# A change to a kernel

A Trainium2 kernel in Tile. Each change is traced through the code before it is run; then its result is given, and at the end why.

## The inputs

From the reference program:

~~~python
D_MODEL = 1024
BATCH = 1
SEQ = 2048
DEPTH = 1
N_HEADS = 16
HEAD_DIM = D_MODEL // N_HEADS
N_MIXERS = 2
CHUNK = 64
LEFT_CHUNKS = 8
BAND = (LEFT_CHUNKS + 1) * CHUNK
REL_CLIP = 128
N_REL = (CHUNK - 1) + REL_CLIP + 1
Q_BLOCK = 128
D_FF = int(math.ceil(D_MODEL * 8 / 3 / 256) * 256)
N_A_LAYERS = (DEPTH + N_MIXERS - 1) // N_MIXERS
RMS_EPS = 1e-6
kernel_name = "hybrid_chunkattn_stickbreak_trunk"
_drawn_inputs = setup_inputs
def setup_inputs(seed: int = 0) -> dict:
    key = jax.random.key(seed)
    ks = jax.random.split(key, 12)
    d, f = D_MODEL, D_FF
    nrm = lambda k, shape, fan: jax.random.normal(k, shape, jnp.float32) * (fan ** -0.5)
    gain = lambda k: 1.0 + 0.02 * jax.random.normal(k, (DEPTH, d), jnp.float32)
    return {
        "x": jax.random.normal(ks[0], (BATCH, SEQ, d), jnp.float32),
        "g_pre_mix": gain(ks[1]),
        "g_post_mix": gain(ks[2]),
        "w_qkv": nrm(ks[3], (DEPTH, d, 3 * d), d),
        "w_o": nrm(ks[4], (DEPTH, d, d), d),
        "rel_bias": 0.5 * jax.random.normal(ks[5], (N_A_LAYERS, N_HEADS, N_REL), jnp.float32),
        "g_pre_ffn": gain(ks[6]),
        "g_post_ffn": gain(ks[7]),
        "w_gate": nrm(ks[8], (DEPTH, d, f), d),
        "w_up": nrm(ks[9], (DEPTH, d, f), d),
        "w_down": nrm(ks[10], (DEPTH, f, d), f),
    }
def setup_inputs(seed=0):
    import zlib
    import numpy as np
    out = dict(_drawn_inputs(seed))
    spreads = {}
    factors = {'g_post_mix': 3.414, 'g_pre_ffn': 3.305, 'g_post_ffn': 4.957}
    for name, (base, spread) in spreads.items():
        noise = np.random.default_rng([zlib.crc32(name.encode()), seed]).standard_normal(out[name].shape)
        drawn = base * np.exp(spread * noise) if base else spread * noise
        out[name] = __import__('jax').numpy.asarray(drawn.astype(out[name].dtype))
    for name, factor in factors.items():
        out[name] = (out[name] * factor).astype(out[name].dtype)
    return out
~~~

## The kernel

This version passes the check below.

~~~python
from contextlib import ExitStack
import concourse.bass as bass
import concourse.tile as tile
from concourse import mybir
from concourse._compat import with_exitstack
from concourse.masks import make_identity
F32 = mybir.dt.float32
F32R = mybir.dt.float32r
AF = mybir.ActivationFunctionType
ALU = mybir.AluOpType
PSUM = bass.MemoryType.PSUM
DRAM = bass.MemoryType.DRAM
P = 128
D = 1024
SEQ = 2048
NH = 16
NPAIR = NH // 2
DFF = 2816
KT = D // P
HALF = 512
GROUP = 2 * HALF
NG = SEQ // GROUP
NF = DFF // P
LEFT = 4
N_REL = 192
EXT = 768
EPS = 1e-6
BIG = 1.0e38
C512 = 0.216
C256 = 0.110
QK_COST = 2 * KT * 3 * C512
V_COST = 4 * KT * 3 * C256
@with_exitstack
def trunk(
    ctx: ExitStack,
    tc: tile.TileContext,
    x: bass.AP,
    gains: bass.AP,
    w_a: bass.AP,
    w_o: bass.AP,
    rel_bias: bass.AP,
    w_gu: bass.AP,
    w_d: bass.AP,
    out: bass.AP,
):
    nc = tc.nc
    pe, act, dve, pool, sp = nc.tensor, nc.scalar, nc.vector, nc.gpsimd, nc.sync
    const = ctx.enter_context(tc.tile_pool(name="const", bufs=1))
    dram = ctx.enter_context(tc.tile_pool(name="dram", bufs=1, space=DRAM))
    wp = ctx.enter_context(tc.tile_pool(name="wp", bufs=2))
    hp = ctx.enter_context(tc.tile_pool(name="hp", bufs=2))
    xp = ctx.enter_context(tc.tile_pool(name="xp", bufs=2))
    ps = ctx.enter_context(tc.tile_pool(name="ps", bufs=2, space=PSUM))
    ident = const.tile([P, P], F32, name="ident")
    make_identity(nc, ident)
    neg_half = const.tile([P, 1], F32, name="neg_half")
    dve.memset(neg_half, -0.5)
    ones = const.tile([P, 1], F32, name="ones")
    dve.memset(ones, 1.0)
    gt = const.tile([P, 4, KT], F32, name="gt")
    sp.dma_start(gt, gains)
    PRE_MIX, POST_MIX, PRE_FFN, POST_FFN = range(4)
    x1_d = [dram.tile([P, KT, HALF], F32, name=f"x1_{i}") for i in range(2 * NG)]
    attn_d = [[dram.tile([P, HALF], F32, name=f"attn_{p}_{i}") for p in range(NPAIR)] for i in range(2 * NG)]
    khist_d = [[dram.tile([P, 2, HALF], F32, name=f"kh_{p}_{g}") for p in range(NPAIR)] for g in range(NG - 1)]
    vhist_d = [[dram.tile([P, 4, 256], F32, name=f"vh_{j}_{g}") for j in range(NPAIR // 2)] for g in range(NG - 1)]
    n_bounce = [0]
    ext_d = dram.tile([NH, EXT], F32, name="ext_d")
    with tc.tile_pool(name="extp", bufs=1) as extp:
        ext = extp.tile([NH, EXT], F32, name="ext")
        dve.memset(ext, 0.0)
        sp.dma_start(ext[:, 64 : 64 + N_REL], rel_bias)
        dve.tensor_copy(
            ext[:, 64 + N_REL :],
            ext[:, 63 + N_REL : 64 + N_REL].to_broadcast([NH, EXT - 64 - N_REL]),
        )
        sp.dma_start(ext_d, ext)
    plan = []
    for g in range(NG):
        plan += [w_a[n] for n in range(3 * NPAIR // 2)]
        plan += [w_o[c] for c in range(4)] * 2
    for g in range(NG):
        for c in range(NF // 2):
            plan += [w_gu[2 * c], w_gu[2 * c + 1], w_d[c]]
    ready = []
    def fetch():
        n = len(ready)
        if n == len(plan):
            return
        hi = wp.tile([P, 2048], F32R, tag="whi", name=f"whi_{n}")
        lo = wp.tile([P, 2048], F32R, tag="wlo", name=f"wlo_{n}")
        for c in range(2):
            s = slice(c * 1024, c * 1024 + 1024)
            raw = wp.tile([P, 1024], F32, tag="raw", name=f"raw_{n}_{c}", bufs=1)
            sp.dma_start(raw, plan[n][:, s])
            act.activation(hi[:, s], raw, AF.Copy)
            dve.tensor_tensor(lo[:, s], raw, hi[:, s].bitcast(F32), op=ALU.subtract)
        ready.append((hi, lo))
    taken = [0]
    def take(kk, ahead=True):
        n = taken[0]
        taken[0] += 1
        if len(ready) == n:
            fetch()
        if ahead:
            fetch()
        return tuple(w.rearrange("p (k c) -> p k c", k=kk) for w in ready[n])
    def products(pt, a_hi, a_lo, b_hi, b_lo, first, last):
        pe.matmul(pt, a_hi, b_hi, start=first, stop=False)
        pe.matmul(pt, a_hi, b_lo, start=False, stop=False)
        pe.matmul(pt, a_lo, b_hi, start=False, stop=last)
    def scratch(name):
        return xp.tile([P, 640], F32, tag="sc", name=name, bufs=4)
    def add_square(src, total, first, eng):
        if first:
            act.activation(total, src, AF.Square)
            return
        sq = scratch("sq")[:, :HALF]
        act.activation(sq, src, AF.Square)
        eng.tensor_tensor(total, total, sq, op=ALU.add)
    def rstd_rows(total, dst):
        pt = ps.tile([P, 4, P], F32, tag="mm", name="pssq")
        for b in range(4):
            pe.transpose(pt[:, b, :], total[:, b * P : b * P + P], ident)
        m = const.tile([P, 4], F32, tag="ms", name="ms", bufs=2)
        dve.reduce_sum(m, pt, axis=mybir.AxisListType.X)
        dve.tensor_scalar(m, m, 1.0 / D, EPS, op0=ALU.mult, op1=ALU.add)
        r = const.tile([P, 4], F32, tag="rs", name="rs", bufs=2)
        pool.tensor_tensor(r, m, neg_half.to_broadcast([P, 4]), op=ALU.pow)
        d = dram.tile([4, P], F32, name=f"rstd_{n_bounce[0]}")
        n_bounce[0] += 1
        sp.dma_start(d.rearrange("b t -> t b"), r)
        e = d[0:1, 0:1]
        sp.dma_start(dst, bass.AP(tensor=e.tensor, offset=e.offset, ap=[[0, P], [1, HALF]]))
    class Prep:
        def __init__(self, src, gain):
            self.src, self.gain = src, gain
        def load(self, eng=None):
            t = xp.tile([P, 10 * HALF], F32, tag="big", name="prep", bufs=1)
            self.t = t.rearrange("p (k c) -> p k c", k=10)
            for k in range(KT):
                sp.dma_start(self.t[:, k, :], self.src[:, k, :])
                add_square(self.t[:, k, :], self.t[:, 8, :], k == 0, eng or pool)
        def rstd(self):
            rstd_rows(self.t[:, 8, :], self.t[:, 9, :])
        def write(self, name):
            ht = hp.tile([P, 2, KT, HALF], F32R, tag="ht", name=name)
            for k in range(KT):
                h = self.t[:, k, :]
                dve.scalar_tensor_tensor(
                    h, h, gt[:, self.gain, k : k + 1], self.t[:, 9, :], op0=ALU.mult, op1=ALU.mult
                )
                act.activation(ht[:, 0, k, :], h, AF.Copy)
                dve.tensor_tensor(ht[:, 1, k, :], h, ht[:, 0, k, :].bitcast(F32), op=ALU.subtract)
            return ht
    class Post:
        def __init__(self, y, nrm, gain, res, dst):
            self.y, self.gain, self.res, self.dst = y, gain, res, dst
            self.total = nrm
        def square(self, dt, src, eng=None):
            add_square(src, self.total, dt == 0, eng or pool)
        def rstd(self):
            rstd_rows(self.total, self.total)
        def write(self, eng=None):
            for dt in range(KT):
                y = self.y[dt]
                io = xp.tile([P, HALF], F32, tag="io", name="res", bufs=3)
                sp.dma_start(io, self.res[:, dt, :])
                dve.scalar_tensor_tensor(
                    y, y, gt[:, self.gain, dt : dt + 1], self.total, op0=ALU.mult, op1=ALU.mult
                )
                (eng or pool).tensor_tensor(io, io, y, op=ALU.add)
                sp.dma_start(self.dst[:, dt, :], io)
    heads = (slice(0, 64), slice(64, 128))
    phase = {}
    hts = {}
    ats = {}
    qs, ks, vs, bias = {}, {}, {}, {}
    def bias_tile(h):
        t = phase["ap"].tile([P, 640], F32, tag="bias", name=f"bias{h}", bufs=3)
        e = ext_d[h : h + 1, 0:1]
        sp.dma_start(t, bass.AP(tensor=e.tensor, offset=e.offset, ap=[[1, P], [1, 640]]))
        pool.memset(t[0:64, 0:64], -BIG)
        pool.memset(t[64:128, 576:640], -BIG)
        return t
    def v_job(g, s, j, whi, wlo):
        ap, ht = phase["ap"], hts[s]
        if s == 0 and g > 0:
            v = ap.tile([P, 4, 256], F32, tag="v", name=f"vh_{g}_{j}", bufs=5)
            sp.dma_start(v, vhist_d[g - 1][j])
            vs[g, -1, j] = v
        v = ap.tile([P, 4, 256], F32, tag="v", name=f"v_{g}_{s}_{j}", bufs=5)
        for t2 in range(2):
            pt = ps.tile([P, 2, 256], F32, tag="mm", name="pv_")
            for u in range(2):
                c = slice((2 * t2 + u) * P, (2 * t2 + u) * P + P)
                for k in range(KT):
                    products(
                        pt[:, u, :], ht[:, 0, k, c], ht[:, 1, k, c], whi[:, k, :], wlo[:, k, :],
                        k == 0, k == KT - 1,
                    )
                    yield 3 * C256
            act.activation(v[:, 2 * t2 : 2 * t2 + 2, :], pt, AF.Copy)
        vs[g, s, j] = v
        if s == 1 and g + 1 < NG:
            sp.dma_start(vhist_d[g][j], v)
    def qk_job(g, s, p, whi, wlo, middle=None, end=None):
        ap, ht = phase["ap"], hts[s]
        q = ap.tile([P, 4, HALF], F32R, tag="q", name=f"q_{g}_{s}_{p}", bufs=2)
        here = slice((s + 1) * HALF, (s + 2) * HALF)
        a, b = heads
        for which in range(2):
            pt = ps.tile([P, HALF], F32, tag="mm", name="pqk")
            c = slice(which * P, which * P + P)
            for k in range(KT):
                products(
                    pt, whi[:, k, c], wlo[:, k, c], ht[:, 0, k, :], ht[:, 1, k, :], k == 0, k == KT - 1
                )
                yield 3 * C512
                if which == 0 and k == KT // 2 and middle:
                    middle()
            if which == 0:
                for h, own in enumerate(heads):
                    act.activation(q[a, h, :], pt[own, :], AF.Copy, scale=0.125)
                    dve.scalar_tensor_tensor(
                        q[a, 2 + h, :], pt[own, :], 0.125, q[a, h, :].bitcast(F32),
                        op0=ALU.mult, op1=ALU.subtract,
                    )
                    act.activation(q[b, h, :], pt[own, :], AF.Copy, scale=0.125)
            else:
                if end:
                    end()
                if s == 0:
                    kk = ap.tile([P, 2, 3 * HALF], F32R, tag="k", name=f"k_{g}_{p}", bufs=2)
                    ks[g, p] = kk
                    if g > 0:
                        sp.dma_start(kk[:, :, 0:HALF].bitcast(F32), khist_d[g - 1][p])
                kk = ks[g, p]
                for h, own in enumerate(heads):
                    act.activation(kk[a, h, here], pt[own, :], AF.Copy)
                    dve.tensor_tensor(
                        kk[b, h, here], pt[own, :], kk[a, h, here].bitcast(F32), op=ALU.subtract
                    )
        qs[g, s, p] = q
        if s == 1 and g + 1 < NG:
            sp.dma_start(khist_d[g][p], kk[:, :, here].bitcast(F32))
    class Attend:
        def __init__(self, g, s, p):
            self.g, self.s, self.p = g, s, p
            self.prev = (g, s) != (0, 0)
            self.sc = {}
            self.pT = None
        def blocks(self, ib):
            if not self.prev:
                return [(r, r) for r in range(ib + 1)]
            return [(r, 4 - ib + r if r <= ib else r - 1 - ib) for r in range(5)]
        def scores(self, ib):
            g, s, p = self.g, self.s, self.p
            ap = phase["ap"]
            if (g, p, "bias") not in bias:
                bias[g, p, "bias"] = [bias_tile(2 * p + h) for h in range(2)]
            q, kk = qs[g, s, p], ks[g, p]
            low, cols = heads[0], slice(ib * P, ib * P + P)
            if self.prev:
                n, k0 = 640, s * HALF + ib * P
                cuts = [(P, 512, 768), (768, 1024, 1408)]
            else:
                n, k0 = (ib + 1) * P, HALF
                cuts = [(0, n), (512, 512 + n)]
            st = phase["psa"].tile([P, 3 * HALF], F32, tag="S", name="st", bufs=1)
            for h in range(2):
                c0 = cuts[h][0]
                for a, b in zip(cuts[h][:-1], cuts[h][1:]):
                    key = slice(k0 + a - c0, k0 + b - c0)
                    pe.matmul(st[:, a:b], q[:, h, cols], kk[:, h, key], start=True, stop=False)
                    pe.matmul(st[:, a:b], q[low, 2 + h, cols], kk[low, h, key], start=False, stop=True)
            for h in range(2):
                c0 = cuts[h][0]
                sc = scratch("sc")
                nmax = ap.tile([P, 1], F32, tag="nmax", name="nmax", bufs=4)
                rows = ap.tile([P, 2], F32, tag="rows", name="rows", bufs=4)
                t = bias[g, p, "bias"][h]
                rev = t[:, n - 1 :: -1] if n == 640 else t[:, 0:n][:, ::-1]
                dve.tensor_tensor_reduce(
                    out=sc[:, :n], in0=st[:, c0 : c0 + n], in1=rev, scale=-1.0, scalar=3.0e38,
                    op0=ALU.add, op1=ALU.min, accum_out=nmax,
                )
                act.activation(
                    sc[:, :n], sc[:, :n], AF.Exp, bias=nmax, scale=-1.0, accum_out=rows[:, 0:1]
                )
                dve.reciprocal(rows[:, 1:2], rows[:, 0:1])
                pool.tensor_scalar(
                    sc[:, :n], sc[:, :n], rows[:, 1:2], 1.0, op0=ALU.mult, op1=ALU.mult
                )
                self.sc[ib, h] = sc
        def transposed(self, ib, fill):
            if self.pT is None:
                t = xp.tile([P, 10 * HALF], F32, tag="big", name="pT", bufs=1)
                self.pT = t.rearrange("p (h r q) -> p h r q", h=2, r=5)
            cols = slice(ib * P, ib * P + P)
            sc = [self.sc.pop((ib, h)) for h in range(2)]
            blocks = self.blocks(ib)
            for h in range(2):
                part = blocks[:4]
                tt = phase["psa"].tile([P, 4, P], F32, tag="tt", name="tt", bufs=2)
                for u, (r, b) in enumerate(part):
                    pe.transpose(tt[:, u, :], sc[h][:, b * P : b * P + P], ident)
                dst = self.pT[:, h, 0 : len(part), cols]
                if h == 0:
                    dve.tensor_copy(dst, tt[:, : len(part), :])
                else:
                    act.activation(dst, tt[:, : len(part), :], AF.Copy)
            fill()
            if self.prev:
                r, b = blocks[4]
                tt = phase["psa"].tile([P, 4, P], F32, tag="tt", name="tt", bufs=2)
                for h in range(2):
                    pe.transpose(tt[:, h, :], sc[h][:, b * P : b * P + P], ident)
                dve.tensor_copy(self.pT[:, :, 4, cols], tt[:, 0:2, :])
        def output(self):
            g, s, p = self.g, self.s, self.p
            j = p // 2
            cur = vs[g, s, j]
            before = (vs[g, 0, j] if s else vs.get((g, -1, j))) if self.prev else None
            terms = [(0, cur, 0, 0, HALF)]
            for r in range(1, 5 if self.prev else 4):
                if self.prev:
                    terms.append((r, before, r - 1, 0, r * P))
                if r < 4:
                    terms.append((r, cur, r, r * P, HALF))
            po = phase["psa"].tile([P, HALF], F32, tag="po", name="po", bufs=1)
            for n, (r, v, kb, c0, c1) in enumerate(terms):
                for h in range(2):
                    c = (p % 2) * P + h * 64
                    pe.matmul(
                        po[heads[h], c0:c1], v[:, kb, c : c + 64], self.pT[:, h, r, c0:c1],
                        start=n == 0, stop=n == len(terms) - 1,
                    )
            if p < NPAIR - 1:
                ot = xp.tile([P, HALF], F32, tag="io", name="ot", bufs=3)
                dve.tensor_copy(ot, po)
                sp.dma_start(attn_d[2 * g + s][p], ot)
            else:
                at = ats[g, s]
                act.activation(at[:, 0, p, :], po, AF.Copy)
                dve.tensor_tensor(at[:, 1, p, :], po, at[:, 0, p, :].bitcast(F32), op=ALU.subtract)
            said.add(("pv", g, s, p))
    def gather(g, s):
        at = hp.tile([P, 2, KT, HALF], F32R, tag="ht", name=f"at_{g}_{s}")
        for p in range(NPAIR - 1):
            a = xp.tile([P, HALF], F32, tag="io", name="al", bufs=3)
            sp.dma_start(a, attn_d[2 * g + s][p])
            act.activation(at[:, 0, p, :], a, AF.Copy)
            dve.tensor_tensor(at[:, 1, p, :], a, at[:, 0, p, :].bitcast(F32), op=ALU.subtract)
        ats[g, s] = at
    def o_half(g, s, at_step):
        while (g, s) not in ats:
            yield None
        at = ats[g, s]
        ap = phase["ap"]
        if s == 0:
            ys = [ap.tile([P, 2, HALF], F32, tag="v", name=f"y_{c}", bufs=5) for c in range(5)]
            y = [ys[n // 2][:, n % 2, :] for n in range(10)]
        else:
            ys = [
                ap.tile([P, 6 * HALF], F32, tag="k", name=f"y_{c}", bufs=2).rearrange("p (k c) -> p k c", k=6)
                for c in range(2)
            ]
            y = [ys[n // 6][:, n % 6, :] for n in range(10)]
        i = 2 * g + s
        post = Post(y[:KT], y[8], POST_MIX, x[i], x1_d[i])
        for dt in range(KT):
            if dt % 2 == 0:
                whi, wlo = take(KT)
            if dt in at_step:
                at_step[dt]()
            pt = ps.tile([P, HALF], F32, tag="mm", name="py")
            c = slice((dt % 2) * P, (dt % 2) * P + P)
            for k in range(KT):
                while k == KT - 1 and ("pv", g, s, NPAIR - 1) not in said:
                    yield None
                products(
                    pt, whi[:, k, c], wlo[:, k, c], at[:, 0, k, :], at[:, 1, k, :], k == 0, k == KT - 1
                )
                yield 3 * C512
            act.activation(y[dt], pt, AF.Copy)
            post.square(dt, pt)
        posts[g, s] = post
    def gate_up(f, s, whi, wlo, middle=None, end=None):
        pts = []
        for which in range(2):
            pt = ps.tile([P, HALF], F32, tag="mm", name="pgu")
            c = slice(which * P, which * P + P)
            for k in range(KT):
                products(
                    pt, whi[:, k, c], wlo[:, k, c], hts[s][:, 0, k, :], hts[s][:, 1, k, :],
                    k == 0, k == KT - 1,
                )
                yield 3 * C512
                if which == 0 and k == KT // 2 and middle:
                    middle()
            pts.append(pt)
        if end:
            end()
        fp = phase["fp"]
        if f % 2 == 0 and s == 0:
            phase["a_hi"] = fp.tile([P, 2, GROUP], F32R, tag="ahi", name=f"ahi_{f}", bufs=2)
            phase["a_lo"] = fp.tile([P, 2, GROUP], F32R, tag="alo", name=f"alo_{f}", bufs=2)
        a_hi, a_lo = phase["a_hi"], phase["a_lo"]
        a = scratch("a")[:, :HALF]
        act.activation(a, pts[0], AF.Silu)
        dve.tensor_tensor(a, a, pts[1], op=ALU.mult)
        cols = slice(s * HALF, s * HALF + HALF)
        act.activation(a_hi[:, f % 2, cols], a, AF.Copy)
        dve.tensor_tensor(a_lo[:, f % 2, cols], a, a_hi[:, f % 2, cols].bitcast(F32), op=ALU.subtract)
    def down(c, whi, wlo, accs, posts=None, at_step=None):
        a_hi, a_lo = phase["a_hi"], phase["a_lo"]
        for n in range(2 * KT):
            s, dt = (n // KT, n % KT) if posts else (n % 2, n // 2)
            if at_step and n in at_step:
                at_step[n]()
            cols = slice(s * HALF, s * HALF + HALF)
            d = slice(dt * P, dt * P + P)
            pt = phase["psf"].tile([P, HALF], F32, tag="pd", name="pd", bufs=6)
            for k in range(2):
                products(
                    pt, whi[:, k, d], wlo[:, k, d], a_hi[:, k, cols], a_lo[:, k, cols], k == 0, k == 1
                )
            yield 6 * C512
            acc = accs[dt][:, cols]
            if c == 0:
                dve.tensor_copy(acc, pt)
            else:
                dve.tensor_tensor(acc, pt, acc, op=ALU.add)
            if posts:
                posts[s].square(dt, acc, dve)
    def run(*steps):
        def go():
            for f in steps:
                f()
        return go
    def dense():
        preps = [Prep(x[s], PRE_MIX) for s in range(2)]
        preps[0].load(dve)
        fetch()
        preps[0].rstd()
        hts[0] = preps[0].write("h_0_0")
        preps[1].load(dve)
        def write(n, name):
            def go():
                hts[n] = preps[n].write(name)
            return go
        for g in range(NG):
            for p in range(NPAIR):
                qw = take(KT, ahead=p > 0)
                if p == 0:
                    vw = take(KT, ahead=False)
                    steps = (preps[1].rstd,), (write(1, f"h_{g}_1"),)
                    if g > 0:
                        last = posts[g - 1, 1]
                        steps = (last.rstd, preps[1].rstd), (last.write, write(1, f"h_{g}_1"))
                    yield from qk_job(g, 0, 0, *qw, middle=run(*steps[0]), end=run(*steps[1]))
                    said.add(("qk", g, 0, 0))
                    yield from v_job(g, 0, 0, *vw)
                    yield from qk_job(g, 1, 0, *qw)
                    said.add(("qk", g, 1, 0))
                    fetch()
                    yield from v_job(g, 1, 0, *vw)
                    continue
                for s in range(2):
                    yield from qk_job(g, s, p, *qw)
                    said.add(("qk", g, s, p))
                if p % 2 == 0:
                    vw = take(KT)
                    for s in range(2):
                        yield from v_job(g, s, p // 2, *vw)
            yield from o_half(g, 0, {})
            n = 2 * (g + 1)
            preps = (
                [Prep(x[n + s], PRE_MIX) for s in range(2)]
                if g + 1 < NG
                else [Prep(x1_d[s], PRE_FFN) for s in range(2)]
            )
            yield from o_half(
                g, 1,
                {
                    1: posts[g, 0].rstd, 2: posts[g, 0].write, 3: preps[0].load, 5: preps[0].rstd,
                    6: write(0, f"h_{g + 1}_0"), 7: preps[1].load,
                },
            )
        for g in range(NG):
            accs = None
            for c in range(NF // 2):
                last = c == NF // 2 - 1
                for f in (2 * c, 2 * c + 1):
                    w = take(KT)
                    hooks = [{}, {}]
                    if f == 0 and g == 0:
                        post = posts[NG - 1, 1]
                        hooks[0] = dict(
                            middle=run(post.rstd, preps[1].rstd),
                            end=run(post.write, write(1, "h2_0_1"), close_attention),
                        )
                    elif f == 0:
                        post = posts["f", g - 1, 1]
                        hooks[0] = dict(middle=post.rstd, end=run(post.write))
                    elif g + 1 < NG and f == NF - 2:
                        preps = [Prep(x1_d[2 * (g + 1) + s], PRE_FFN) for s in range(2)]
                        hooks[0] = dict(middle=preps[0].load)
                        hooks[1] = dict(end=preps[0].rstd)
                    elif g + 1 < NG and f == NF - 1:
                        hooks[0] = dict(end=write(0, f"h2_{g + 1}_0"))
                        hooks[1] = dict(end=preps[1].load)
                    for s in range(2):
                        yield from gate_up(f, s, *w, **hooks[s])
                if accs is None:
                    accs = [
                        phase["fp"].tile([P, GROUP], F32, tag=f"acc{dt}", name=f"acc_{g}_{dt}", bufs=1)
                        for dt in range(KT)
                    ]
                w = take(2)
                if not last:
                    yield from down(c, *w, accs)
                    continue
                mine = []
                for s in range(2):
                    nrm = phase["fp"].tile([P, HALF], F32, tag="nrm", name=f"nrm_{g}_{s}", bufs=2)
                    cols = slice(s * HALF, s * HALF + HALF)
                    mine.append(
                        Post(
                            [a[:, cols] for a in accs], nrm,
                            POST_FFN, x1_d[2 * g + s], out[2 * g + s],
                        )
                    )
                    posts["f", g, s] = mine[-1]
                steps = {10: mine[0].rstd, 12: mine[0].write}
                if g + 1 < NG:
                    steps[6] = preps[1].rstd
                    steps[8] = write(1, f"h2_{g + 1}_1")
                yield from down(c, *w, accs, mine, steps)
        end = posts["f", NG - 1, 1]
        end.rstd()
        end.write(dve)
    def open_ffn():
        phase["fp"] = stack_f.enter_context(tc.tile_pool(name="fp", bufs=2))
        phase["psf"] = stack_f.enter_context(tc.tile_pool(name="psf", bufs=2, space=PSUM))
    def close_attention():
        stack_a.close()
        open_ffn()
    said = set()
    posts = {}
    stack_a, stack_f = ExitStack(), ExitStack()
    ctx.enter_context(tc.manual_schedule(engines={mybir.EngineType.PE}))
    phase["ap"] = stack_a.enter_context(tc.tile_pool(name="ap", bufs=2))
    phase["psa"] = stack_a.enter_context(tc.tile_pool(name="psa", bufs=2, space=PSUM))
    work = dense()
    spent = [0.0]
    owed = [0.0]
    def fill(t):
        owed[0] += t
        while owed[0] > 0:
            c = next(work)
            if c is None:
                owed[0] = 0.0
                return
            spent[0] += c
            owed[0] -= c
    def until(key):
        while key not in said:
            c = next(work)
            assert c is not None, key
            spent[0] += c
            owed[0] -= c
    for g in range(NG):
        until(("qk", g, 0, 0))
        spent[0] = owed[0] = 0.0
        jobs = [Attend(g, i % 2, i // 2) for i in range(2 * NPAIR)]
        due, total = [], 0.0
        for p in range(NPAIR):
            seq = []
            if p == 0:
                seq = [("v", 0), ("qk", 1), ("v", 1)]
            else:
                seq = [("qk", 0), ("qk", 1)] + ([("v", 0), ("v", 1)] if p % 2 == 0 else [])
            for kind, s in seq:
                total += QK_COST if kind == "qk" else V_COST
                i = 2 * p + s
                due.append((4 * i - 1.4 if kind == "qk" else 4 * i + 4, total))
        slots = 8 * NPAIR
        for t in range(-1, slots):
            left = [(c - spent[0]) / max(d - t, 0.5) for d, c in due if c > spent[0]]
            rate = max(left + [3.8])
            if t + 1 < slots:
                job = jobs[(t + 1) // 4]
                until(("qk", g, job.s, job.p))
                job.scores((t + 1) % 4)
            fill(0.25 * rate)
            if t > 0 and t % 4 == 0:
                jobs[t // 4 - 1].output()
                i = t // 4 - 1
                fill(0.2 * rate)
            else:
                fill(0.2 * rate)
            if t >= 0:
                jobs[t // 4].transposed(t % 4, lambda: fill(0.15 * rate))
            fill(0.4 * rate)
            for s in range(2):
                if (g, s) not in ats and ("qk", g, s, NPAIR - 1) in said and ("pv", g, s, NPAIR - 2) in said:
                    gather(g, s)
        fill(2.0)
        jobs[-1].output()
    for c in work:
        pass
    stack_f.close()
_INS = ["x", "gains", "w_a", "w_o", "rel_bias", "w_gu", "w_d"]
def _layout(inputs):
    import numpy as np
    a = {k: np.asarray(v) for k, v in inputs.items()}
    def rows(w):
        return np.transpose(w.reshape(-1, P, w.shape[1]), (1, 0, 2))
    wqkv, wo, wg, wu, wd = (rows(a[n][0]) for n in ("w_qkv", "w_o", "w_gate", "w_up", "w_down"))
    slabs = []
    for p in range(NPAIR):
        slabs.append(
            np.concatenate([wqkv[:, :, P * p : P * p + P], wqkv[:, :, D + P * p : D + P * p + P]], axis=2)
        )
        if p % 2 == 0:
            c = 2 * D + P * p
            slabs.append(wqkv[:, :, c : c + 256])
    gu = [
        np.concatenate([wg[:, :, P * f : P * f + P], wu[:, :, P * f : P * f + P]], axis=2) for f in range(NF)
    ]
    gains = np.stack([a[n][0] for n in ("g_pre_mix", "g_post_mix", "g_pre_ffn", "g_post_ffn")])
    return {
        "x": np.transpose(a["x"].reshape(SEQ // HALF, HALF, KT, P), (0, 3, 2, 1)),
        "gains": np.transpose(gains.reshape(4, KT, P), (2, 0, 1)),
        "w_a": np.stack([s.reshape(P, 2048) for s in slabs]),
        "w_o": np.stack([wo[:, :, 256 * c : 256 * c + 256].reshape(P, 2048) for c in range(4)]),
        "rel_bias": a["rel_bias"].reshape(NH, N_REL),
        "w_gu": np.stack([s.reshape(P, 2048) for s in gu]),
        "w_d": np.stack([wd[:, 2 * c : 2 * c + 2, :].reshape(P, 2048) for c in range(NF // 2)]),
    }
def kernel(**inputs):
    import numpy as np
    import concourse.bacc as bacc
    from concourse.bass_utils import run_bass_kernel_spmd
    nc = bacc.Bacc("TRN2", target_bir_lowering=False, num_devices=1)
    arrays, args = {}, []
    laid = _layout(inputs)
    for name in _INS:
        v = np.ascontiguousarray(laid[name])
        arrays[f"in_{name}"] = v
        args.append(nc.dram_tensor(f"in_{name}", v.shape, mybir.dt.from_np(v.dtype), kind="ExternalInput").ap())
    out = nc.dram_tensor("out_dram", (SEQ // HALF, P, KT, HALF), F32, kind="ExternalOutput").ap()
    with tile.TileContext(nc) as tc:
        trunk(tc, *args, out)
    r = run_bass_kernel_spmd(nc, [arrays], core_ids=[0])
    y = r.results[0]["out_dram"]
    return np.ascontiguousarray(np.transpose(y, (0, 3, 2, 1))).reshape(1, SEQ, D)
~~~

## The check

Each version is built for the chip and then run in the instruction-level simulator with its race detector on. The run must end, and the outputs must be finite and agree with the reference within bounds. A version can fail by a data race, a semaphore race, a deadlock, NaN or inf, wrong values, a read of memory that it has not written, or a refusal by the build. The simulator fills memory that was never written with NaN and refuses most reads of bytes that still belong to an earlier tile. Tile gives a tile its slot at its first write; tiles of one tag take their slots in the order in which the code first writes them, while other ready work may be reordered; a deadlock over slots is found when the kernel is built. The race detector takes semaphore waits and drains, with what follows from them, as order. Queue order serves between TensorE's matmuls and transposes, except in the row-tile case below; on another engine it does not order a compute instruction's write after an earlier compute instruction's read, whatever the distance. It also counts as data races, when nothing orders them, two engines on one PSUM bank and 32-partition quadrant, reads included; two matmuls from different row tiles of one tiling mode into one bank and quadrant; and two Pool instructions in which different Q7 cores both read or both write the same 16 partitions, the cores being counted from each operand's start partition. A wait on an engine's compute instruction covers its earlier compute instructions. Most reads of SBUF or PSUM bytes last written under another tensor's name are refused, padding included.

## Change 1, to the kernel above

~~~diff
--- before.py
+++ after.py
@@ -55,7 +55,7 @@
     make_identity(nc, ident)
     neg_half = const.tile([P, 1], F32, name="neg_half")
     dve.memset(neg_half, -0.5)
-    ones = const.tile([P, 1], F32, name="ones")
+    ones = const.tile([P, P], F32, name="ones")
     dve.memset(ones, 1.0)
     gt = const.tile([P, 4, KT], F32, name="gt")
     sp.dma_start(gt, gains)
@@ -118,7 +118,7 @@
         sq = scratch("sq")[:, :HALF]
         act.activation(sq, src, AF.Square)
         eng.tensor_tensor(total, total, sq, op=ALU.add)
-    def rstd_rows(total, dst):
+    def rstd_rows(total, dst, near=False):
         pt = ps.tile([P, 4, P], F32, tag="mm", name="pssq")
         for b in range(4):
             pe.transpose(pt[:, b, :], total[:, b * P : b * P + P], ident)
@@ -127,6 +127,14 @@
         dve.tensor_scalar(m, m, 1.0 / D, EPS, op0=ALU.mult, op1=ALU.add)
         r = const.tile([P, 4], F32, tag="rs", name="rs", bufs=2)
         pool.tensor_tensor(r, m, neg_half.to_broadcast([P, 4]), op=ALU.pow)
+        if near:
+            diag = scratch("diag")[:, :HALF].rearrange("p (b t) -> p b t", b=4)
+            pt = ps.tile([P, 4, P], F32, tag="mm", name="prs")
+            for b in range(4):
+                dve.tensor_scalar(diag[:, b, :], ident, r[:, b : b + 1], 1.0, op0=ALU.mult, op1=ALU.mult)
+                pe.matmul(pt[:, b, :], ones, diag[:, b, :], start=True, stop=True)
+            act.activation(dst, pt.rearrange("p b t -> p (b t)"), AF.Copy)
+            return
         d = dram.tile([4, P], F32, name=f"rstd_{n_bounce[0]}")
         n_bounce[0] += 1
         sp.dma_start(d.rearrange("b t -> t b"), r)
@@ -141,15 +149,18 @@
             for k in range(KT):
                 sp.dma_start(self.t[:, k, :], self.src[:, k, :])
                 add_square(self.t[:, k, :], self.t[:, 8, :], k == 0, eng or pool)
-        def rstd(self):
-            rstd_rows(self.t[:, 8, :], self.t[:, 9, :])
-        def write(self, name):
-            ht = hp.tile([P, 2, KT, HALF], F32R, tag="ht", name=name)
+        def rstd(self, near=False):
+            rstd_rows(self.t[:, 8, :], self.t[:, 9, :], near)
+        def norm(self):
             for k in range(KT):
                 h = self.t[:, k, :]
                 dve.scalar_tensor_tensor(
                     h, h, gt[:, self.gain, k : k + 1], self.t[:, 9, :], op0=ALU.mult, op1=ALU.mult
                 )
+        def split(self, name):
+            ht = hp.tile([P, 2, KT, HALF], F32R, tag="ht", name=name)
+            for k in range(KT):
+                h = self.t[:, k, :]
                 act.activation(ht[:, 0, k, :], h, AF.Copy)
                 dve.tensor_tensor(ht[:, 1, k, :], h, ht[:, 0, k, :].bitcast(F32), op=ALU.subtract)
             return ht
@@ -159,8 +170,8 @@
             self.total = nrm
         def square(self, dt, src, eng=None):
             add_square(src, self.total, dt == 0, eng or pool)
-        def rstd(self):
-            rstd_rows(self.total, self.total)
+        def rstd(self, near=False):
+            rstd_rows(self.total, self.total, near)
         def write(self, eng=None):
             for dt in range(KT):
                 y = self.y[dt]
@@ -204,7 +215,9 @@
         vs[g, s, j] = v
         if s == 1 and g + 1 < NG:
             sp.dma_start(vhist_d[g][j], v)
-    def qk_job(g, s, p, whi, wlo, middle=None, end=None):
+    def qk_job(g, s, p, whi, wlo, start=None, middle=None, end=None):
+        if start:
+            start()
         ap, ht = phase["ap"], hts[s]
         q = ap.tile([P, 4, HALF], F32R, tag="q", name=f"q_{g}_{s}_{p}", bufs=2)
         here = slice((s + 1) * HALF, (s + 2) * HALF)
@@ -219,17 +232,16 @@
                 yield 3 * C512
                 if which == 0 and k == KT // 2 and middle:
                     middle()
+            if which == 1 and end:
+                end()
+            t = xp.tile([P, HALF], F32, tag="io", name="t", bufs=3)
+            act.activation(t, pt, AF.Copy, scale=(0.125, 1.0)[which])
             if which == 0:
                 for h, own in enumerate(heads):
-                    act.activation(q[a, h, :], pt[own, :], AF.Copy, scale=0.125)
-                    dve.scalar_tensor_tensor(
-                        q[a, 2 + h, :], pt[own, :], 0.125, q[a, h, :].bitcast(F32),
-                        op0=ALU.mult, op1=ALU.subtract,
-                    )
-                    act.activation(q[b, h, :], pt[own, :], AF.Copy, scale=0.125)
+                    act.activation(q[a, h, :], t[own, :], AF.Copy)
+                    dve.tensor_tensor(q[a, 2 + h, :], t[own, :], q[a, h, :].bitcast(F32), op=ALU.subtract)
+                    pool.tensor_scalar(q[b, h, :], t[own, :], 1.0, 1.0, op0=ALU.mult, op1=ALU.mult)
             else:
-                if end:
-                    end()
                 if s == 0:
                     kk = ap.tile([P, 2, 3 * HALF], F32R, tag="k", name=f"k_{g}_{p}", bufs=2)
                     ks[g, p] = kk
@@ -237,9 +249,9 @@
                         sp.dma_start(kk[:, :, 0:HALF].bitcast(F32), khist_d[g - 1][p])
                 kk = ks[g, p]
                 for h, own in enumerate(heads):
-                    act.activation(kk[a, h, here], pt[own, :], AF.Copy)
+                    act.activation(kk[a, h, here], t[own, :], AF.Copy)
                     dve.tensor_tensor(
-                        kk[b, h, here], pt[own, :], kk[a, h, here].bitcast(F32), op=ALU.subtract
+                        kk[b, h, here], t[own, :], kk[a, h, here].bitcast(F32), op=ALU.subtract
                     )
         qs[g, s, p] = q
         if s == 1 and g + 1 < NG:
@@ -358,21 +370,23 @@
             yield None
         at = ats[g, s]
         ap = phase["ap"]
-        if s == 0:
+        if s == 1:
             ys = [ap.tile([P, 2, HALF], F32, tag="v", name=f"y_{c}", bufs=5) for c in range(5)]
-            y = [ys[n // 2][:, n % 2, :] for n in range(10)]
+            y = [ys[n // 2][:, n % 2, :] for n in range(9)]
         else:
             ys = [
                 ap.tile([P, 6 * HALF], F32, tag="k", name=f"y_{c}", bufs=2).rearrange("p (k c) -> p k c", k=6)
                 for c in range(2)
             ]
-            y = [ys[n // 6][:, n % 6, :] for n in range(10)]
+            y = [ys[n // 6][:, n % 6, :] for n in range(9)]
         i = 2 * g + s
-        post = Post(y[:KT], y[8], POST_MIX, x[i], x1_d[i])
+        post = Post(y[1:], y[0], POST_MIX, x[i], x1_d[i])
         for dt in range(KT):
             if dt % 2 == 0:
                 whi, wlo = take(KT)
             if dt in at_step:
+                while ("pv", g, 1, NPAIR - 1) not in said:
+                    yield None
                 at_step[dt]()
             pt = ps.tile([P, HALF], F32, tag="mm", name="py")
             c = slice((dt % 2) * P, (dt % 2) * P + P)
@@ -386,7 +400,9 @@
             act.activation(y[dt], pt, AF.Copy)
             post.square(dt, pt)
         posts[g, s] = post
-    def gate_up(f, s, whi, wlo, middle=None, end=None):
+    def gate_up(f, s, whi, wlo, start=None, middle=None, end=None):
+        if start:
+            start()
         pts = []
         for which in range(2):
             pt = ps.tile([P, HALF], F32, tag="mm", name="pgu")
@@ -416,7 +432,7 @@
     def down(c, whi, wlo, accs, posts=None, at_step=None):
         a_hi, a_lo = phase["a_hi"], phase["a_lo"]
         for n in range(2 * KT):
-            s, dt = (n // KT, n % KT) if posts else (n % 2, n // 2)
+            s, dt = n // KT, n % KT
             if at_step and n in at_step:
                 at_step[n]()
             cols = slice(s * HALF, s * HALF + HALF)
@@ -433,7 +449,7 @@
             else:
                 dve.tensor_tensor(acc, pt, acc, op=ALU.add)
             if posts:
-                posts[s].square(dt, acc, dve)
+                posts[s].square(dt, acc)
     def run(*steps):
         def go():
             for f in steps:
@@ -443,25 +459,28 @@
         preps = [Prep(x[s], PRE_MIX) for s in range(2)]
         preps[0].load(dve)
         fetch()
-        preps[0].rstd()
-        hts[0] = preps[0].write("h_0_0")
-        preps[1].load(dve)
-        def write(n, name):
+        preps[0].rstd(True)
+        preps[0].norm()
+        hts[0] = preps[0].split("h_0_0")
+        preps[1].load()
+        def split(n, name):
             def go():
-                hts[n] = preps[n].write(name)
+                hts[n] = preps[n].split(name)
             return go
         for g in range(NG):
             for p in range(NPAIR):
                 qw = take(KT, ahead=p > 0)
                 if p == 0:
                     vw = take(KT, ahead=False)
-                    steps = (preps[1].rstd,), (write(1, f"h_{g}_1"),)
-                    if g > 0:
+                    if g == 0:
+                        steps = dict(end=run(preps[1].rstd, preps[1].norm, split(1, "h_0_1")))
+                    else:
                         last = posts[g - 1, 1]
-                        steps = (last.rstd, preps[1].rstd), (last.write, write(1, f"h_{g}_1"))
-                    yield from qk_job(g, 0, 0, *qw, middle=run(*steps[0]), end=run(*steps[1]))
+                        steps = dict(start=split(1, f"h_{g}_1"), middle=last.rstd, end=last.write)
+                    yield from qk_job(g, 0, 0, *qw, **steps)
                     said.add(("qk", g, 0, 0))
                     yield from v_job(g, 0, 0, *vw)
+                    said.add(("v", g))
                     yield from qk_job(g, 1, 0, *qw)
                     said.add(("qk", g, 1, 0))
                     fetch()
@@ -474,43 +493,48 @@
                     vw = take(KT)
                     for s in range(2):
                         yield from v_job(g, s, p // 2, *vw)
-            yield from o_half(g, 0, {})
             n = 2 * (g + 1)
             preps = (
                 [Prep(x[n + s], PRE_MIX) for s in range(2)]
                 if g + 1 < NG
                 else [Prep(x1_d[s], PRE_FFN) for s in range(2)]
             )
+            yield from o_half(g, 0, {6: preps[0].load})
+            first = posts[g, 0]
             yield from o_half(
                 g, 1,
                 {
-                    1: posts[g, 0].rstd, 2: posts[g, 0].write, 3: preps[0].load, 5: preps[0].rstd,
-                    6: write(0, f"h_{g + 1}_0"), 7: preps[1].load,
+                    1: run(preps[0].rstd, first.rstd), 2: run(preps[0].norm, split(0, f"h_{g + 1}_0")),
+                    3: preps[1].load, 4: first.write, 6: preps[1].rstd, 7: preps[1].norm,
                 },
             )
         for g in range(NG):
+            end = g == NG - 1
             accs = None
             for c in range(NF // 2):
-                last = c == NF // 2 - 1
                 for f in (2 * c, 2 * c + 1):
+                    if end and f == NF - 1:
+                        break
                     w = take(KT)
                     hooks = [{}, {}]
                     if f == 0 and g == 0:
                         post = posts[NG - 1, 1]
                         hooks[0] = dict(
-                            middle=run(post.rstd, preps[1].rstd),
-                            end=run(post.write, write(1, "h2_0_1"), close_attention),
+                            start=split(1, "h2_0_1"), middle=post.rstd, end=run(post.write, close_attention)
                         )
                     elif f == 0:
-                        post = posts["f", g - 1, 1]
-                        hooks[0] = dict(middle=post.rstd, end=run(post.write))
-                    elif g + 1 < NG and f == NF - 2:
+                        pq = [posts["f", g - 1, s] for s in range(2)]
+                        hooks[0] = dict(start=split(1, f"h2_{g}_1"), middle=pq[1].rstd, end=pq[0].write)
+                        hooks[1] = dict(end=pq[1].write)
+                    elif not end and f == NF - 4:
                         preps = [Prep(x1_d[2 * (g + 1) + s], PRE_FFN) for s in range(2)]
-                        hooks[0] = dict(middle=preps[0].load)
-                        hooks[1] = dict(end=preps[0].rstd)
-                    elif g + 1 < NG and f == NF - 1:
-                        hooks[0] = dict(end=write(0, f"h2_{g + 1}_0"))
-                        hooks[1] = dict(end=preps[1].load)
+                        hooks[0] = dict(start=preps[0].load)
+                    elif not end and f == NF - 3:
+                        hooks[0] = dict(start=preps[0].rstd)
+                        hooks[1] = dict(start=preps[0].norm)
+                    elif not end and f == NF - 1:
+                        hooks[0] = dict(end=split(0, f"h2_{g + 1}_0"))
+                        hooks[1] = dict(middle=lambda: preps[1].load(dve))
                     for s in range(2):
                         yield from gate_up(f, s, *w, **hooks[s])
                 if accs is None:
@@ -518,29 +542,28 @@
                         phase["fp"].tile([P, GROUP], F32, tag=f"acc{dt}", name=f"acc_{g}_{dt}", bufs=1)
                         for dt in range(KT)
                     ]
-                w = take(2)
-                if not last:
-                    yield from down(c, *w, accs)
+                if c < NF // 2 - 1:
+                    yield from down(c, *take(2), accs)
                     continue
                 mine = []
                 for s in range(2):
                     nrm = phase["fp"].tile([P, HALF], F32, tag="nrm", name=f"nrm_{g}_{s}", bufs=2)
                     cols = slice(s * HALF, s * HALF + HALF)
                     mine.append(
-                        Post(
-                            [a[:, cols] for a in accs], nrm,
-                            POST_FFN, x1_d[2 * g + s], out[2 * g + s],
-                        )
+                        Post([t[:, cols] for t in accs], nrm, POST_FFN, x1_d[2 * g + s], out[2 * g + s])
                     )
                     posts["f", g, s] = mine[-1]
-                steps = {10: mine[0].rstd, 12: mine[0].write}
-                if g + 1 < NG:
-                    steps[6] = preps[1].rstd
-                    steps[8] = write(1, f"h2_{g + 1}_1")
-                yield from down(c, *w, accs, mine, steps)
-        end = posts["f", NG - 1, 1]
-        end.rstd()
-        end.write(dve)
+                if not end:
+                    steps = {4: preps[1].rstd, 8: preps[1].norm, 12: mine[0].rstd}
+                    yield from down(c, *take(2), accs, mine, steps)
+                    continue
+                w = take(KT)
+                wd = take(2)
+                yield from gate_up(f, 0, *w)
+                yield from gate_up(f, 1, *w)
+                yield from down(c, *wd, accs, mine, {10: mine[0].rstd, 11: mine[0].write})
+                mine[1].rstd(True)
+                mine[1].write(dve)
     def open_ffn():
         phase["fp"] = stack_f.enter_context(tc.tile_pool(name="fp", bufs=2))
         phase["psf"] = stack_f.enter_context(tc.tile_pool(name="psf", bufs=2, space=PSUM))
@@ -572,14 +595,14 @@
             spent[0] += c
             owed[0] -= c
     for g in range(NG):
-        until(("qk", g, 0, 0))
+        until(("v", g))
         spent[0] = owed[0] = 0.0
         jobs = [Attend(g, i % 2, i // 2) for i in range(2 * NPAIR)]
         due, total = [], 0.0
         for p in range(NPAIR):
             seq = []
             if p == 0:
-                seq = [("v", 0), ("qk", 1), ("v", 1)]
+                seq = [("qk", 1), ("v", 1)]
             else:
                 seq = [("qk", 0), ("qk", 1)] + ([("v", 0), ("v", 1)] if p % 2 == 0 else [])
             for kind, s in seq:
~~~

### Trace

1. Hunks in the diff's order.
 - `ones` grows from `[P, 1]` to `[P, P]` in `const`.
 - `rstd_rows` gains `near`: a `diag` tile (tag `sc`), a second `mm` bank `prs`, four matmuls and an ACT copy into `dst`.
 - `Prep.write` becomes `norm` and `split`; `Post.rstd` takes `near`.
 - `qk_job` gains `start`, and copies `pt` to a tile `t` (tag `io`, 3 slots) from which q and k are built; a Pool op writes `q[b, h, :]`.
 - `o_half` swaps tags (`k` for s=0, `v` for s=1), keeps 9 slices, and builds `Post(y[1:], y[0], ...)`; its hooks wait for the last `pv`.
 - `gate_up` gains `start`; `down` orders by half and adds the squares on Pool.
 - `dense` moves hooks; the last chunk delays its final `gate_up`; the attention loop starts at `("v", g)`.

2. Space, in bytes per partition with 32-byte padding.
 `wp`: 4×8192 + 4096 = 36864. `hp`: 65536. `xp`: 10240 + 20480 + 6144 = 36864. `ap`: v 20480, q 16384, k 24576, bias 7680, nmax and rows 256, in all 69376. `const`: 512 + 32 + 512 + 128 + 64 + 64 = 1312.
 The attention sum is 209952. In the FFN phase `fp` is 32768 + 32768 + 4096 = 69632, giving 210208. The Trainium skill's SBUF page leaves about 208 KiB, 212992 bytes, so both fit. PSUM is unchanged: 2+3+2+1 and 2+6 banks.

3. The `near` path. Is any operand unwritten or illegal?
 `diag[:, b, :]` is written from `ident` and `r[:, b : b + 1]` before its matmul. `ones` is full from the memset. `ones.T @ diag` puts r of each token on every partition. Four complete groups share one 2 KiB bank; the skill's PSUM page says a `first_mm` clears bits and not data, so finished columns survive. The ACT copy reads after all four matmuls. This closes.

4. `qk_job`. The scale 0.125 is applied to `t` for which=0 and 1.0 for which=1.
 For h=0, `q[a, 0, :]` takes `t[0:64]`, the low part takes the difference, and Pool copies to partitions 64 to 127. The two Pool ops write different columns of q, both from partition 64, so the same Q7 cores write the same partitions, and they read different partitions of `t`; Pool works on SBUF only, and `t` and q are in SBUF, so the pair is legal. `t` is one `io` tile with readers on ACT, DVE and Pool, then released. Could it hold up `ot`? For its q and k targets, no cycle shows in the printed lines.

5. Tag `big`, one slot. In `o_half(g, 0)`, `{6: preps[0].load}` runs only after `("pv", g, 1, NPAIR - 1)` is said, so the last `pT` has been read in code before the new tile is written. Then norm and split at dt=2 of s=1, the next load at dt=3, its norm at dt=7, and its split at the `start` hook. The order is consistent.

6. Tag `ht`, two slots. `h_1_0` follows `at_0_0`, whose last reader was `o_half(0, 0)`; `h_1_1` is split at `start`, after `o_half(0, 1)`. Since `start()` runs in the s=0 call, before the s=1 call reads `hts[s]`, names are in place.

7. `o_half`: do the slices that `Post` reads match those written?
 `y` holds 9 slices, 0 to 8. `Post(y[1:], y[0], ...)` makes `post.y[n]` = `y[n+1]` and `post.total` = `y[0]`. The loop's evacuation is the unchanged `act.activation(y[dt], pt, AF.Copy)`, with the local `y`.
 - dt=0: ACT copies to `y[0]`, then `post.square(0, pt)` runs `act.activation(total, src, AF.Square)` into the same `y[0]`. The projection of row tile 0 is lost; the sum starts correctly.
 - dt=1: the copy goes to `y[1]`, which is `post.y[0]`; the square is added to `y[0]`.
 - dt=4: the copy goes to `y[4]`, which is `post.y[3]`.
 - dt=7: the copy goes to `y[7]`, which is `post.y[6]`.
 No trip writes `y[8]`, which is `post.y[7]`. Is it written elsewhere? `square` and `rstd` write only `total`. `Post.write` is the sole other toucher.

8. The read. `Post.write` at dt=7 takes `y = self.y[7]`, which is `y[8]`, and runs `dve.scalar_tensor_tensor(y, y, gt..., self.total, ...)` with `y` as an input. For s=0, `y[8]` is `ys[1][:, 2, :]`, since 8 // 6 = 1 and 8 % 6 = 2. `ys[1]` gets its `k` slot at the write of `y[6]`; its third 2048-byte part still holds columns of an earlier `k` tile. This is reached in g=0, at `4: first.write` of `o_half(0, 1)`. For s=1, `y[8]` is `ys[4][:, 0, :]`, a `v` tile that nothing wrote before. The read is on every schedule. The other seven row tiles are also shifted by one, which would give wrong values in `x1_d`.

9. Remaining places. `down` with `s, dt = n // KT, n % KT` covers all 16 pairs, and its hooks at 10 and 12 come after the first half ends at n=7. In the last chunk, the `break` leaves f = NF-1, `take(KT)` then `take(2)` follow the plan's order, and `a_hi` was made at f = NF-2. `mine[1].rstd(True)` uses `psf` and `ps` tiles still open. These close.

10. Weighing. The unwritten `y[8]` is certain. It is met in the first attention group, before the output could be compared, so the shifted values would come second. No build cycle or space excess was found. The forecast is a refused read of bytes that belong to an earlier tile.

Verdict before the run: it reads memory that it has not written, or goes out of bounds (chance of passing: 3 in 100).

### Result

The version read memory that it had not written, or went out of bounds.

~~~text
RuntimeError: Attempt to read data for sbuf tensor y_1_4565 (id: 558) accessed memory that's potentially conflicting with
  - k_0_7_4352 (line 246, id: 523)
~~~

## Trying a fix

Steps 7 and 8 found this: y_1_4565 (id 558) is `ys[1]` of `o_half(0, 0)`, whose unwritten third part still belongs to k_0_7_4352 (id 523, line 246). The repair must evacuate into the slices that `Post` holds, keeping `y[0]` for the total.

~~~diff
--- before.py
+++ after.py
@@ -398,5 +398,5 @@
                 )
                 yield 3 * C512
-            act.activation(y[dt], pt, AF.Copy)
+            act.activation(post.y[dt], pt, AF.Copy)
             post.square(dt, pt)
         posts[g, s] = post
~~~

Row tile dt now goes to `y[dt + 1]`, so `y[1]` to `y[8]` are all written and `y[0]` holds only the squares. Space is unchanged. For s=0 the second `k` slot is now needed at dt=5, still well after the last scores under the printed pacing. The remaining risk is a fault in the moved hooks or the new Pool copies that the first message hid; the traced order of slots speaks against one. Chance of passing: 85 in 100.

The patched version passed the check.

The pass confirms that `act.activation(post.y[dt], pt, AF.Copy)` fills the slices that `Post.write` reads, and that no other fault stops the check; the patched version was not run on a chip. The patch cures the fault and keeps all of the change, with no extra wait. The need for the second `k` slot at dt=5 brought no slot cycle in the build.

## Why change 1 failed

The rule that decides the case is the check's: most reads of bytes last written under another tensor's name are refused, this one among them. Before the change, `Post(y[:KT], y[8], ...)` protected these lines: the loop stored into exactly the eight slices that `Post.write` read, and the sum stood apart in `y[8]`, which `square` fills at dt=0.

The bytes in question, 4096 to 6143 of the slot, were last written as the keys of s=1 for the pair's first head, high parts on partitions 0 to 63 and low parts on 64 to 127.

By the code a chip would also be wrong: stale data in one row tile of each half (keys for s=0, values for s=1), product 0 overwritten by its square, and the other seven products each one row tile out of place.

The trace in hindsight. The forecast before the first run was right. Steps 7 and 8 decided it. The byte sums of step 2 recount to 209952 and 210208.

Step 9 is false in "uses `psf` and `ps` tiles": `rstd_rows` takes its banks from `ps` alone, and `diag` comes from `xp`.

Step 4 left the hold on `io` at "no cycle shows in the printed lines", which is not a proof; the patched version keeps those lines and passes in the simulator. The failing run ended on a read, so the build had found no slot cycle.

The shifted rows, which step 8 found and step 10 put second, are absent from the patched version too, because the store and the read now go through the same list.

To carry over. When a change moves an accumulator to the front of a list of slices and passes on a shifted view, list the indices that the producing loop writes beside those that the consumer reads, and check that every index read is also written, and that the accumulator's index is not among those that the loop stores into.
